# A change to a kernel

A Trainium2 kernel in raw Bass. Each change is traced through the code before it is run; then its result is given, and at the end why.

## The inputs

From the reference program:

~~~python
D_MODEL = 1024
BATCH = 1
SEQ = 512
DEPTH = 2
DEC_BATCH = 8
DEC_SEQ = 1
PAST_LEN = 1024
PAGE_SIZE = 128
N_MIXERS = 2
N_GLA_LAYERS = (DEPTH + 1) // 2
N_NSA_LAYERS = DEPTH // 2
D_FF = 4 * D_MODEL
EPS = 1e-6
GLA_HEADS = 4
GLA_DK_TOT = D_MODEL // 2
GLA_DV_TOT = D_MODEL
GLA_DK = GLA_DK_TOT // GLA_HEADS
GLA_DV = GLA_DV_TOT // GLA_HEADS
GLA_GATE_RANK = 16
GLA_TAU = 16.0
GLA_CHUNK = 64
GLA_IN = 2 * GLA_DK_TOT + 2 * GLA_DV_TOT + GLA_GATE_RANK
NSA_HEADS = 16
NSA_KV_HEADS = 4
NSA_GROUP = NSA_HEADS // NSA_KV_HEADS
HEAD_DIM = D_MODEL // NSA_HEADS
NSA_QD = NSA_HEADS * HEAD_DIM
NSA_KVD = NSA_KV_HEADS * HEAD_DIM
NSA_IN = NSA_QD + 6 * NSA_KVD + 3 * NSA_HEADS
L_CMP = 32
CMP_STRIDE = 16
CMP_HIDDEN = 4 * HEAD_DIM
L_SLC = 64
SLC_RATIO = L_SLC // CMP_STRIDE
N_SEL = 16
WINDOW = 512
NSA_QBLOCK = 64
ROT_DIM = HEAD_DIM // 4
ROPE_THETA = 500000.0
kernel_name = 'gla_nsa_hybrid_step'
~~~

The reference program's inputs, by name, type and shape:

~~~text
x_prompt: float32 [1, 512, 1024]
x_sample: float32 [8, 1, 1024]
state_gla: float32 [1, 8, 4, 128, 256]
cache_k_cmp: float32 [1, 80, 128, 4, 64]
cache_v_cmp: float32 [1, 80, 128, 4, 64]
cache_k_slc: float32 [1, 80, 128, 4, 64]
cache_v_slc: float32 [1, 80, 128, 4, 64]
cache_k_win: float32 [1, 8, 512, 4, 64]
cache_v_win: float32 [1, 8, 512, 4, 64]
page_table: int32 [8, 8]
norm_mix: float32 [2, 1024]
norm_mlp: float32 [2, 1024]
mlp_up: float32 [2, 1024, 4096]
mlp_down: float32 [2, 4096, 1024]
gla_w_in: float32 [1, 1024, 3088]
gla_w_gate2: float32 [1, 16, 512]
gla_b_gate: float32 [1, 512]
gla_g_out: float32 [1, 256]
gla_w_out: float32 [1, 1024, 1024]
nsa_w_in: float32 [1, 1024, 2608]
nsa_b_gate: float32 [1, 48]
nsa_g_q: float32 [1, 64]
nsa_g_k: float32 [1, 3, 64]
nsa_g_kcmp: float32 [1, 64]
nsa_cmp_pe: float32 [1, 2, 32, 64]
nsa_cmp_w1: float32 [1, 2, 32, 64, 256]
nsa_cmp_b1: float32 [1, 2, 256]
nsa_cmp_w2: float32 [1, 2, 256, 64]
nsa_w_out: float32 [1, 1024, 1024]
~~~

## The kernel

This version passes the check below. Parts that the changes do not touch are left out, as marked.

~~~python
import numpy as np
import concourse.bass as bass
from concourse import mybir
from contextlib import ExitStack
F32 = mybir.dt.float32
F32R = mybir.dt.float32r
BF16 = mybir.dt.bfloat16
I32 = mybir.dt.int32
ALU = mybir.AluOpType
ACT = mybir.ActivationFunctionType
AX = mybir.AxisListType
D = 1024
NP = 512
NS = 8
# ... lines 15 to 19 left out
TT = NP // 128
# ... lines 21 to 27 left out
HD = 64
KV, GQ = 4, 4
# ... lines 30 to 32 left out
CS = 16
# ... lines 34 to 38 left out
HH = PAST // CS
# ... lines 40 to 42 left out
PST = 5
# ... lines 44 to 48 left out
PANELS = 4
BLOCKS = 2 * DC
# ... lines 51 to 69 left out
def trunk(nc, ins, outs):
    ctx = ExitStack()
    with ctx:
# ... lines 73 to 174 left out
        kvt = carve("kvt", 5 * 12 * 128).rearrange("p (t n) -> p t n", t=5)
# ... lines 176 to 198 left out
        rows16 = [cols("hT", 0, 4096), W(0, 4096)]
# ... lines 200 to 202 left out
        xt_raw = [cols("lq", 768 * b, 768) for b in range(2)]
        ws_raw = [cols("lq", 1536 + 256 * b, 256) for b in range(2)]
        xt_high = [part(f"xt_high{b}", at["kvt"][0] + 1536 * 2 * b, 768) for b in range(3)]
        xt_rest = [part(f"xt_rest{b}", start, 768)
                   for b, start in enumerate((at["kvt"][0] + 1536, at["kvt"][0] + 1536 * 3, wk + 4352))]
        xt_part = [xt_high, xt_rest]
        st2 = W(10 * T, 1024).rearrange("p (s n) -> p s n", s=2)
        hid = W(10 * T + 1024, 1024).rearrange("p (c m n) -> p c m n", c=2, n=HH)
# ... lines 211 to 260 left out
        full = [sem(f"full{s}") for s in range(4)] + [sem("full_out_bank"), sem("full_cmp_bank")]
# ... lines 262 to 319 left out
        nsa_small_in = sem("nsa_small_in")
# ... lines 321 to 330 left out
        kv_out = sem("kv_out")
        cmp_out = sem("cmp_out")
# ... lines 333 to 335 left out
        rows_in = [sem(f"rows_in{p}") for p in range(2)]
        st_copied = sem("st_copied")
        xt_odd_high_ready, xt_dif_rest_ready = sem("xt_odd_high_ready"), sem("xt_dif_rest_ready")
# ... lines 339 to 357 left out
        full_mm = sem("full_mm")
# ... lines 359 to 379 left out
        def product(name, s):
            assert name not in turn
            turn[name] = (s, count[s])
            count[s] += 1
# ... lines 384 to 409 left out
        for what, n in GLA_STEPS:
# ... lines 411 to 418 left out
        chunks = [("kv", j) for j in KV_FIRST] + [("q", c) for c in range(DC)] + [("kv", j) for j in KV_LAST]
        kv_turned = {j: n + 1 for n, j in enumerate(KV_FIRST + KV_LAST)}
        is_roped = [kind == "q" or j in ROPED for kind, j in chunks]
        turned = [sum(is_roped[:n]) for n in range(len(chunks) + 1)]
        def steps():
            for n in range(len(chunks) + 3):
                if n < len(chunks):
                    yield "z", n
                if 0 <= n - 2 < len(chunks) and is_roped[n - 2]:
                    yield "sw", n - 2
                if 0 <= n - 1 < len(chunks) and is_roped[n - 1]:
                    yield "nm", n - 1
                if n >= len(chunks) and n < len(chunks) + 2:
                    yield ("gt", "gates")[n - len(chunks)], 0
                if 0 <= n - 3 < len(chunks) and chunks[n - 3][0] == "kv":
                    yield "tok", n - 3
# ... lines 435 to 471 stand in the diff
                n_act += 1
                copied[r, sp] = n_act
# ... lines 474 to 479 stand in the diff
                split_into[r, sp] = (n_act, n_dve)
            elif what == "g" and r % 5 < 4:
                n_hid += 2
            elif what == "ge":
                n_hid += 1
                hid_count[r] = n_hid
        def middle_bank(r):
            return slot[2 + r % 2][:, 1, :]
        def tokens_of(r):
            return (512, 768) if r % 5 < 4 else (128, 128)
        for what, r, sp in compression_steps():
# ... lines 491 to 497 stand in the diff
                product((what, r), 3)
        UNITS = DC * 2 * TT
        GROUPS = UNITS // 8
        def attention_steps():
            yield "prep", 0
            yield "rest", 0
            yield "cs", 0
            yield "cw", 0
            for u in range(UNITS + LAG + 1):
                j = u // 8 + 1
                if u < UNITS:
                    yield "s", u
                if u % 8 == 1 and j < GROUPS:
                    yield "prep", j
# ... lines 512 to 526 left out
        for what, n in attention_steps():
# ... lines 528 to 551 left out
        def where(name, i=None, n=0):
            if i is None:
                return turn[name]
            slots, base, per = turn[name]
            s = n % len(slots)
            return slots[s], i * per + (base[s] + n // len(slots))
        def claim(eng, name, i=None, n=0):
            s, k = where(name, i, n)
            if not isinstance(k, int) or k > 0:
                eng.wait_ge(free[s], k)
            return slot[s], full[s]
        def await_product(eng, name, i=None, n=0):
            s, k = where(name, i, n)
            eng.wait_ge(full[s], k + 1)
# ... lines 566 to 576 left out
        KV_OUT, CMP_OUT = 16 * 6, 16 * 6
# ... lines 578 to 597 left out
        def _(sp):
# ... lines 599 to 637 left out
            def rows_out(i):
                sp.wait_ge(kvt_ready, kv_turned[2 * i + 1])
                for o, src in ((4 + 2 * i, kvt[:, 0:TT, 256 * i:256 * i + 256]),
                               (5 + 2 * i, kvt[0:NS, TT, 256 * i:256 * i + 256])):
                    if o % 2 == 0:
                        dst = outs[o].rearrange("l o (t p) k d -> p (l o t) (k d)", p=128)
                    else:
                        dst = outs[o].rearrange("l b o k d -> (l b) (o k d)")
                    sp.dma_start(dst, src).then_inc(cmp_out if i < 3 else kv_out, 16)
            load_tiles(TILE_FF0, 16)
            for t in range(TILE_NSA_IN, TILE_NSA_OUT):
                load_tile(t, t % 2)
                if t == TILE_NSA_IN + 1:
                    sp.wait_ge(x_ready, X_FF0)
                    sp.dma_start(wgate.rearrange("p c n -> p (c n)"), ins["wgate"]).then_inc(nsa_small_in, 16)
                    sp.dma_start(w2.rearrange("p k c n -> p (k c n)"), ins["w2"]).then_inc(nsa_small_in, 16)
                    sp.dma_start(pages, ins["pages"]).then_inc(nsa_small_in, 16)
# ... lines 655 to 660 stand in the diff
                    sp.wait_ge(tile_used[1], (TILE_NSA_OUT - 1) // 2)
                else:
                    sp.wait_ge(w1_sum_rest_ready, 24)
                    sp.wait_ge(pe_sum_ready, 1)
                sp.dma_start(w1.rearrange("p j n -> p (j n)"), ins["w1"][kv, :, :]).then_inc(w1_in, 16)
# ... lines 666 to 677 stand in the diff
                sp.wait_ge(full[n % 2], where(("s", n))[1] + 1)
            for g in range(2):
                win_load("k_win", g, win_keys[g], win_in[2])
            sp.wait_ge(no_ready, GROUPS)
# ... lines 682 to 696 left out
        def _(pool):
# ... lines 698 to 715 left out
            def gla_weights_rest(n):
# ... lines 717 to 719 left out
                nc.gpsimd.tensor_tensor(gw_rest2[:, t % 2, :, columns], ring[:, t % 2, :, columns], high.bitcast(F32),
                                        ALU.subtract).then_inc(gw_rest_ready, 1)
# ... lines 722 to 731 left out
            def out_weights_rest(n):
                s, columns = (TILE_GLA_OUT + n // 4) % 2, slice(128 * (n % 4), 128 * (n % 4) + 128)
                pool.wait_ge(ow_high_ready, n + 1)
                nc.gpsimd.tensor_tensor(gw_rest2[:, s, :, columns], ring[:, s, :, columns],
                                        go_high_w[n % 4][:, :, :].bitcast(F32), ALU.subtract).then_inc(ow_rest_ready, 1)
# ... lines 737 to 741 left out
            for what, n in GLA_STEPS:
                if what == "db":
                    decay_keys(n)
                elif what == "st":
                    pool.wait_ge(st_ready, n + 1)
                    pool.dma_start(outs[2].rearrange("l b h k v -> (l b h) k v")[n, :, :],
                                   sT[:, n % 2, TT - 1, :]).then_inc(gs_out[n % 2], 16)
                elif what == "nr":
# ... lines 750 to 757 left out
            for n in range(1, DC):
                out_weights_rest(n)
            def gather(dst, cache, g, s):
                pool.indirect_dma_start(out=dst, out_offset=None, in_=ins[cache],
# ... lines 762 to 772 stand in the diff
                    nc.gpsimd.tensor_tensor(pw_part[0][1][:, :, 0:48], wgate, pw_part[0][0][:, :, 0:48].bitcast(F32),
                                            ALU.subtract).then_inc(pw_rest_ready, 1)
                    return
                t = TILE_NSA_IN + n // 4
                high, rest = projection_parts(n)
                nc.gpsimd.tensor_tensor(rest[:, :, :], ring[:, t % 2, :, 128 * (n % 4):128 * (n % 4) + 128],
                                        high[:, :, :].bitcast(F32), ALU.subtract).then_inc(pw_rest_ready, 1)
# ... lines 780 to 785 left out
            for c in range(DC // 2):
                pool.wait_ge(mixed_high_ready, DC + c + 1)
                nc.gpsimd.tensor_tensor(u_part[1][:, c, :], hT[:, c, :], u_part[0][:, c, :].bitcast(F32),
                                        ALU.subtract).then_inc(mixed_rest_ready[0], 1)
            for what, n in steps():
                if what == "z" and n + 2 <= len(chunks):
                    projection_rest(n + 2)
                    if n == 6:
# ... lines 794 to 796 left out
                        rows_load(0)
                elif what == "sw":
                    pool.wait_ge(full[where(("sw", n))[0]], where(("sw", n))[1] + 1)
# ... lines 800 to 828 stand in the diff
                for a in range(2):
                    rows = pst[:, n % PST, a, 0:w]
                    last = nc.gpsimd.tensor_scalar(rows, rows, small[:, 8 * (n % 4) + 6 + a:8 * (n % 4) + 7 + a], None, ALU.mult)
                last.then_inc(p_ready, 1)
            pool.wait_ge(full_mm, 80)
            for what, n in attention_steps():
                if what == "prep":
# ... lines 836 to 838 left out
                    if n == GROUPS - 2:
                        gather(slc_rows[0], "k_slc", 0, slc_in[0])
                    elif n == GROUPS - 1:
                        pool.wait_ge(w1_in, 48)
                        gather(slc_rows[1], "k_slc", 1, slc_in[1])
# ... lines 844 to 847 left out
            pool.wait_ge(full[1], where(("s", UNITS - 1))[1] + 1)
            pool.wait_ge(full[0], where(("s", UNITS - 2))[1] + 1)
# ... lines 850 to 856 left out
            nc.gpsimd.memset(cols("nq", 0, (CS + RT + 2) * 128), 0.0).then_inc(prob_zero, 1)
# ... lines 858 to 860 left out
            for n in range(DC):
                s, columns = (TILE_NSA_OUT + n // 4) % 2, slice(128 * (n % 4), 128 * (n % 4) + 128)
                pool.wait_ge(ow_high_ready, DC + n + 1)
                nc.gpsimd.tensor_tensor(gw_rest2[:, s, :, columns], ring[:, s, :, columns],
                                        no_high_w[n % 4][:, :, :].bitcast(F32), ALU.subtract).then_inc(ow_rest_ready, 1)
            pool.wait_ge(y_ready, 2 * DC)
            pool.dma_start(outs[0].rearrange("o (t p) n -> p (o t) n", p=128), yout).then_inc(y_out, 16)
            pool.dma_start(outs[1].rearrange("b o n -> b (o n)"), youts).then_inc(y_out, 16)
# ... lines 869 to 871 left out
            pool.wait_ge(kv_out, KV_OUT)
# ... lines 873 to 875 left out
        def _(act):
# ... lines 877 to 904 left out
            for c in range(DC):
# ... lines 906 to 910 left out
                if c == 4:
                    act.wait_ge(gla_small_in, 48)
                    nc.scalar.activation(wgr_part[0][:, :, :], wgr, ACT.Copy).then_inc(wgr_high_ready, 1)
# ... lines 914 to 918 left out
            for n in range(GH):
                act.wait_ge(full[where(("gq", n))[0]], where(("gq", n))[1] + 1)
# ... lines 921 to 927 left out
            for n in range(GH):
                act.wait_ge(full[where(("gk", n))[0]], where(("gk", n))[1] + 1)
# ... lines 930 to 944 left out
            for n in range(20):
# ... lines 946 to 949 left out
                rows = 128 if t < TT else NS
# ... lines 951 to 1056 left out
            def projection_high(n):
# ... lines 1058 to 1066 left out
                nc.scalar.activation(projection_parts(n)[0][:, :, :], ring[:, t % 2, :, 128 * (n % 4):128 * (n % 4) + 128],
                                     ACT.Copy).then_inc(pw_high_ready, 1)
            def nsa_out_weights_high(n):
                nc.scalar.activation(no_high_w[n % 4][:, :, :], ring[:, (TILE_NSA_OUT + n // 4) % 2, :,
                                                                    128 * (n % 4):128 * (n % 4) + 128],
                                     ACT.Copy).then_inc(ow_high_ready, 1)
            def feed_forward(layer, x_before):
                base = TILE_FF1 if layer else TILE_FF0
                def weights_high(i, k):
# ... lines 1076 to 1078 left out
                    nc.scalar.activation(w_part[k % 4][0][:, :, :], ring[:, s, :, 128 * (k % 4):128 * (k % 4) + 128],
                                         ACT.Copy).then_inc(w_high_ready, 1)
# ... lines 1081 to 1083 left out
                else:
                    act.wait_ge(kv_out, KV_OUT)
                for c in range(DC):
# ... lines 1087 to 1096 left out
                    nc.scalar.activation(h_part[0][:, c, :], gx2[:, c % 2, :], ACT.Copy).then_inc(h_high_ready, 1)
# ... lines 1098 to 1100 left out
                def panel(i, last):
                    for n in range(BLOCKS):
                        ps, fr = await_product(act, ("ff", layer), i, n)
                        done = i * DC + (PANELS * DC * layer + n + 1)
                        if n < DC:
# ... lines 1106 to 1108 left out
                            act.wait_ge(relu_ready, done)
# ... lines 1110 to 1114 left out
                        if n < DC:
                            act.wait_ge(usq_ready, done)
# ... lines 1117 to 1125 left out
            for c in range(DC):
                act.wait_ge(h_ready, DC + c + 1)
                nc.scalar.activation(u_part[0][:, c, :], hT[:, c, :], ACT.Copy).then_inc(mixed_high_ready, 1)
# ... lines 1129 to 1137 left out
            for n, (kind, j) in enumerate(chunks):
# ... lines 1139 to 1143 left out
                nc.scalar.activation(halves(z4[:, n % 4, :]), tok(ps), ACT.Copy).then_inc(z_ready, 1)
# ... lines 1145 to 1153 left out
            nc.scalar.activation(halves(z4[0:48, 0, :]), tok(ps)[0:48, :, :], ACT.Copy).then_inc(z_ready, 1)
# ... lines 1155 to 1159 left out
            for what, r, sp in compression_steps():
                kv, g = r // 5, r % 5
                rows_turned = (8 if g < 4 else 2) * HH
                if what == "x":
                    if g == 0:
                        if sp == 0:
                            act.wait_ge(w1_in, 16 * (kv + 2))
# ... lines 1167 to 1186 stand in the diff
                        act.wait_ge(xt_odd_high_ready, copied[r, sp])
                    act.sem_inc(free[where(("xt2", r, sp))[0]], 1)
# ... lines 1189 to 1195 stand in the diff
                        act.wait_ge(full[3], where(("c", r - 1))[1] + 1)
                    middle = middle_bank(r).rearrange("p (c j) -> p c j", c=2)
                    nc.scalar.activation(hid.rearrange("p c m n -> p c (m n)").rearrange("p c (j x) -> p c j x", x=2),
                                         middle.unsqueeze(3).to_broadcast([128, 2, 256, 2]), ACT.Copy).then_inc(hid_ready, 1)
                elif what == "ge":
                    ps, fr = await_product(act, ("hid", r))
                    act.wait_ge(bias_ready, kv + 1)
                    if g < 4:
                        act.wait_ge(hid_ready, hid_count[r] - 1)
                        act.sem_inc(fr, 1)
                    else:
                        act.wait_ge(full[3], where(("c", r - 1))[1] + 1)
                    for c in range(2):
                        h2 = hid[:, c, :, :].rearrange("p m n -> p (m n)")[:, 0:rows_turned]
# ... lines 1210 to 1212 left out
                    if g == 4:
                        act.wait_ge(hid_ready, hid_count[r])
# ... lines 1215 to 1224 left out
                elif what == "cn":
                    ps, fr = await_product(act, ("cn", r))
# ... lines 1227 to 1243 left out
            for what, n in exps_behind():
                if what == "prep":
                    p, t = n // 4, n % 4
                    q = slice(128 * t, 128 * t + 128)
                    if n == 0:
                        act.wait_ge(full_mm, 80)
# ... lines 1250 to 1252 left out
                    for e in range(2):
                        for half in (e, 1 - e):
                            nc.scalar.activation(ks_high[e][64 * half:64 * half + 64, p, :, q],
                                                 nk[64 * e:64 * e + 64, p::2, q], ACT.Copy).then_inc(ks_high_ready, 1)
# ... lines 1257 to 1259 left out
                elif what == "s":
# ... lines 1261 to 1265 left out
                    if n >= PST:
                        act.wait_ge(full[2], where(("t", n - PST))[1] + 1)
# ... lines 1268 to 1274 left out
                elif what == "t":
                    t = unit(n)[1]
                    ps, fr = await_product(act, ("t", n))
                    if n == 0:
                        act.wait_ge(kv_out, KV_OUT)
                        act.wait_ge(cmp_out, CMP_OUT)
                    if n >= 4:
                        act.wait_ge(pv_done, n // 2 - 1)
                    nc.scalar.activation(ptt[n % 4][:, 0:t + 1, :, :].rearrange("p k a q -> p a k q"),
                                         ps[:, :, 0:128 * (t + 1)].rearrange("p a (k q) -> p a k q", q=128),
                                         ACT.Copy).then_inc(pt_ready, 1)
                    act.wait_ge(pt_ready, n + 1)
                    act.sem_inc(fr, 1)
                elif what == "ct":
# ... lines 1289 to 1291 left out
                    nc.scalar.activation(pct[:, n % 2, :, :], ps[:, 0, 0:256].rearrange("p (e q) -> p e q", e=2),
                                         ACT.Copy).then_inc(pct_ready, 1)
# ... lines 1294 to 1342 left out
        def _(dve):
# ... lines 1344 to 1555 left out
            def weights_rest(layer, i, k):
                base = TILE_FF1 if layer else TILE_FF0
                s = (base + k // 4) % 2
                done = i * BLOCKS + (PANELS * BLOCKS * layer + k + 1)
# ... lines 1560 to 1562 left out
                if k % 4 == 3:
                    dve.wait_ge(w_rest_ready, done)
                    dve.sem_inc(tile_used[s], 1)
            def feed_forward(layer, before):
# ... lines 1567 to 1570 left out
                def panel(i, last):
                    for n in range(BLOCKS):
                        ps, fr = await_product(dve, ("ff", layer), i, n)
                        if n < DC:
                            u = usq2[:, n % 2, :]
                            done = i * DC + (PANELS * DC * layer + n + 1)
                            dve.wait_ge(relu_ready, done)
# ... lines 1578 to 1587 left out
                        if n < DC:
                            dve.wait_ge(u_high_ready, done)
                            nc.vector.tensor_tensor(u_part[1][:, n, :], u, u_part[0][:, n, :].bitcast(F32),
                                                    ALU.subtract).then_inc(u_rest_ready, 1)
# ... lines 1592 to 1599 left out
            for c in range(DC // 2, DC):
                dve.wait_ge(mixed_high_ready, DC + c + 1)
                nc.vector.tensor_tensor(u_part[1][:, c, :], hT[:, c, :], u_part[0][:, c, :].bitcast(F32),
                                        ALU.subtract).then_inc(mixed_rest_ready[1], 1)
# ... lines 1604 to 1606 left out
            dve.wait_ge(nsa_small_in, 48)
# ... lines 1608 to 1620 left out
            for what, n in steps():
# ... lines 1622 to 1636 left out
                elif what == "tok":
                    ps, fr = await_product(dve, ("tok", n))
                    nc.vector.tensor_copy(kvt[:, 0:TT, 128 * j:128 * j + 128], ps[:, 0, :].rearrange("p (t n) -> p t n", t=TT))
                    nc.vector.tensor_copy(kvt[0:NS, TT, 128 * j:128 * j + 128], ps[0:NS, 1, 0:128]).then_inc(kvt_ready, 1)
# ... lines 1641 to 1649 left out
            for x in xt_raw:
                link(nc.vector.tensor_copy(x[:, 766:768], cols("zerosb", 0, 2)))
            dve.wait_ge(cmp_out, CMP_OUT)
            link(nc.vector.memset(kcz, 0.0))
            for what, r, sp in compression_steps():
                kv, g = r // 5, r % 5
# ... lines 1656 to 1660 left out
                    dve.wait_ge(bias_ready, r + 1)
                    dve.sem_inc(fr, 1)
                elif what == "x":
                    if g == 0:
# ... lines 1665 to 1672 stand in the diff
                            if j == 0:
                                if of:
                                    dve.wait_ge(bias_ready, 1)
                                ins_ = nc.vector.tensor_scalar(pe_sum, w1[:, j, :], column, None, ALU.mult)
                            else:
                                ins_ = nc.vector.scalar_tensor_tensor(pe_sum, w1[:, j, :], column, pe_sum, ALU.mult, ALU.add)
                            link(ins_)
                        if sp == (6 if r == 1 else 7):
                            dve.sem_inc(pe_sum_ready, 1)
# ... lines 1682 to 1690 stand in the diff
                        nc.vector.tensor_tensor(w1_part[1][:, sp::8, :], w1[:, sp::8, :],
                                                w1_part[0][:, sp::8, :].bitcast(F32), ALU.subtract).then_inc(w1_sum_rest_ready, 1)
                        dve.wait_ge(w1_high_ready, 16 * kv + 2 * sp + 2)
# ... lines 1694 to 1711 stand in the diff
                elif what == "cn":
                    w = 252 if g < 4 else 2 * NBP
                    reciprocal_root(kcr[:, 0:w])
                    for p in range(2):
# ... lines 1716 to 1725 left out
                elif what == "c" and kv == 1:
# ... lines 1727 to 1744 left out
            for what, n in attention_steps():
                if what == "prep":
                    p, t, x = n // 4, n % 4, n % 2
                    q = slice(128 * t, 128 * t + 128)
                    if n == 0:
                        dve.wait_ge(full_mm, 80)
                    elif n >= 2:
                        dve.wait_ge(full[1], where(("s", 8 * n - 9))[1] + 1)
                        dve.wait_ge(full[0], where(("s", 8 * n - 10))[1] + 1)
# ... lines 1754 to 1757 left out
                    for e in range(2):
                        own, other = slice(64 * e, 64 * e + 64), slice(64 - 64 * e, 128 - 64 * e)
                        nc.vector.tensor_tensor(qs[other, x, e, :, :], nq[own, 4 * p:4 * p + 4, q],
                                                qs[own, x, e, :, :].bitcast(F32), ALU.subtract).then_inc(qk_ready, 1)
                elif what == "rest":
# ... lines 1763 to 1765 left out
                    for e in range(2):
                        own = slice(64 * e, 64 * e + 64)
                        nc.vector.tensor_tensor(ks_rest[e][own, p, :, q], nk[own, p::2, q],
                                                ks_high[e][own, p, :, q].bitcast(F32), ALU.subtract).then_inc(qk_ready, 1)
                elif what == "cs":
# ... lines 1771 to 1776 left out
                    if n:
                        dve.wait_ge(full[CMP_BANK], where(("ct", n - 1))[1] + 1)
                    nc.vector.tensor_tensor(pcs, sc, spread(cw[0]), ALU.subtract).then_inc(c_diff, 1)
# ... lines 1780 to 1913 left out
        def _(pe):
# ... lines 1915 to 1977 left out
            for n in range(20):
# ... lines 1979 to 1981 left out
                rows = 128 if t < TT else NS
# ... lines 1983 to 2105 left out
            for what, n in steps():
# ... lines 2107 to 2126 left out
                elif what == "gates":
                    pe.wait_ge(z_ready, len(chunks) + 1)
                    ps, fu = claim(pe, ("gates", 0))
                    for t in range(5):
                        rows = 128 if t < TT else NS
                        last = nc.tensor.transpose(ps[0:rows, 0, 48 * t:48 * t + 48], z4[0:48, 0, 128 * t:128 * t + rows],
                                                   ident[0:48, 0:48])
                    last.then_inc(fu, 1)
                else:
                    if is_roped[n]:
                        pe.wait_ge(roped, turned[n] + 1)
                    pe.wait_ge(z_ready, n + 1)
                    src = nk[:, {4: 0, 5: 1, 8: 2, 9: 3}[j], :] if j in (4, 5, 8, 9) else z4[:, n % 4, :]
                    ps, fu = claim(pe, ("tok", n))
                    for t in range(TT):
                        nc.tensor.transpose(ps[:, 0, 128 * t:128 * t + 128], src[:, 128 * t:128 * t + 128], ident)
                    nc.tensor.transpose(ps[0:NS, 1, 0:128], src[:, NP:T], ident).then_inc(fu, 1)
            for what, r, sp in compression_steps():
                kv, g = r // 5, r % 5
                nr, nb, seqs = (128, NB, 2) if g < 4 else (NP // CS, NBP, 1)
                hr = nr // seqs
                w = seqs * nb
                if what == "pb":
                    pe.wait_ge(pe_sum_ready, r + 1)
                    ps, fu = claim(pe, ("pb", r))
                    for c in range(2):
                        last = mm(ps[:, 0, c:c + 1], pe_sum[:, 128 * c:128 * c + 128], C("tri")[:, 127:128],
# ... lines 2154 to 2167 stand in the diff
                            psh, fuh = claim(pe, ("hid", r))
                        pe.wait_ge(xt_dif_rest_ready, split_into[r, sp][1])
                        if g == 0:
                            pe.wait_ge(w1_sum_rest_ready, 24 * kv + 3 * sp + 3)
                    if g == 4:
                        half = int(what == "mb")
                        for wp, xp in terms:
                            last = mm(psh[:, 0, 0:256], xt_part[xp][b][:, half:half + 128],
                                      w1_part[wp][:, 8 * half + sp, :], start=sp == 0 and half == 0 and wp == xp,
                                      stop=sp == 7 and half == 1 and wp == 1)
                    elif what == "ma":
                        for c in range(2):
                            for half in range(2):
                                for wp, xp in terms:
                                    last = mm(psh[:, c, 256 * half:256 * half + 256],
# ... lines 2183 to 2186 left out
                    else:
                        for c in range(2):
                            for wp, xp in terms:
                                last = mm(middle_bank(r)[:, 256 * c:256 * c + 256], ws_part[wp][:, sp, 128 * c:128 * c + 128],
                                          xt_part[xp][b][:, 0:256], start=sp == 0 and c == 0 and wp == xp,
                                          stop=sp == 7 and wp == 1, skip_group_check=True)
# ... lines 2193 to 2199 stand in the diff
                    pe.wait_ge(hid_rows_ready, kv + 1)
                    for c in range(2):
                        last = nc.tensor.transpose(slot[s][:, 1, 128 * c:128 * c + 128], hid_rows[:, 128 * c:128 * c + 128], ident)
                    last.then_inc(full[s], 1)
                elif what == "c":
                    hid_of = lambda c: hid[:, c, :, :].rearrange("p m n -> p (m n)")[:, 0:KV * nr]\
                        .rearrange("p (m n) -> p m n", n=hr)
                    pe.wait_ge(hid_ready, hid_count[r])
                    ps, fu = claim(pe, ("c", r))
                    if kv == 0:
                        for h in range(KV):
# ... lines 2211 to 2303 left out
            def turn_keys(m):
# ... lines 2305 to 2313 left out
                src = (win_keys[g] if half == 2 else slc_rows[g]).rearrange("q (s x) -> q s x", x=256)
# ... lines 2315 to 2446 left out
def kernel(**inputs):
# ... lines 2448 to 2472 left out
    rows16 = lambda c: c[0].reshape(-1, CS * KV * HD)
# ... lines 2474 to 2499 left out
    outs = [nc.dram_tensor(f"out_{i:02d}", s, F32, kind="ExternalOutput").ap() for i, s in enumerate(shapes)]
# ... lines 2501 to 2503 left out
~~~

## The check

Each version is built for the chip and then run in the instruction-level simulator with its race detector on. The run must end, and the outputs must be finite and agree with the reference within bounds. A version can fail by a data race, a semaphore race, a deadlock, NaN or inf, wrong values, a read of memory that it has not written, or a refusal by the build. The simulator fills memory that was never written with NaN and refuses most reads of bytes that still belong to an earlier tile.

## Change 1, to the kernel above

~~~diff
--- before.py
+++ after.py
@@ -435,37 +435,52 @@
         product(("ms", 2), 2)
         for what, n in steps():
             product((what, n), {"z": n % 2, "nm": 2, "sw": 3, "tok": 3, "gt": 0, "gates": 1}[what])
+        def group_places(full, prompt):
+            for sp in range(3):
+                yield full, sp
+            for sp in range(5):
+                yield prompt, sp
+                yield full, 3 + sp
+            for sp in range(5, 8):
+                yield prompt, sp
+        PLACES = [(r, sp) for r in range(3) for sp in range(8)] + list(group_places(3, 4)) + \
+                 [(r, sp) for r in range(5, 8) for sp in range(8)] + list(group_places(8, 9))
+        place = {at_: i for i, at_ in enumerate(PLACES)}
+        CACHED = [0, 1, 2, 3, 5, 6, 7, 8]
         def compression_steps():
             def tail(what, r):
                 if what != "cn" or r < 5:
                     yield what, r, 0
-            tails = {10: [(0, "g")], 16: [(0, "ge")], 18: [(0, "c"), (1, "g")], 20: [(0, "cn")],
-                     19: [(1, "ge")], 22: [(1, "c")], 24: [(1, "cn")]}
-            for done in range(2, 9):
-                for sp, what in ((2, "g"), (3, "ge"), (4, "c"), (6, "cn")):
-                    tails[8 * done + 8 + sp] = [(done, what)]
-            for i in range(80):
-                r, sp = i // 8, i % 8
+            tails = {10: [(0, "g")], 16: [(0, "ge")], 18: [(0, "c"), (1, "g")], 19: [(1, "ge")], 20: [(0, "cn")],
+                     22: [(1, "c")], 24: [(1, "cn")], 26: [(2, "g")], 27: [(2, "ge")], 28: [(2, "c")], 30: [(2, "cn")],
+                     40: [(3, "g")], 41: [(3, "ge")], 42: [(3, "c"), (4, "hc")], 44: [(3, "cn"), (4, "ht")],
+                     45: [(4, "ge")], 46: [(4, "c")], 48: [(4, "cn")], 50: [(5, "g")], 51: [(5, "ge")], 52: [(5, "c")],
+                     58: [(6, "g")], 59: [(6, "ge")], 60: [(6, "c")], 66: [(7, "g")], 67: [(7, "ge")], 68: [(7, "c")],
+                     79: [(8, "g")]}
+            for i, (r, sp) in enumerate(PLACES):
                 yield "x", r, sp
+                if i + 1 < len(PLACES) and PLACES[i + 1][0] % 5 == 4:
+                    yield "st", *PLACES[i + 1]
                 if i:
-                    yield "xs", (i - 1) // 8, (i - 1) % 8
+                    yield "xs", *PLACES[i - 1]
                 if i >= 2:
-                    yield "ma", (i - 2) // 8, (i - 2) % 8
-                if (r, sp) in ((1, 7), (6, 1)):
+                    yield "ma", *PLACES[i - 2]
+                if i in (15, 49):
                     yield "pb", r // 5, 0
-                if r == 5 and sp == 2:
-                    yield "ht", 4, 0
                 for done, what in tails.get(i, ()):
                     yield from tail(what, done)
                 if i >= 2:
-                    yield "mb", (i - 2) // 8, (i - 2) % 8
+                    yield "mb", *PLACES[i - 2]
             yield "xs", 9, 7
-            for sp in (6, 7):
-                yield "ma", 9, sp
-                yield "mb", 9, sp
-            for what in ("ht", "ge", "c"):
+            yield "ma", 9, 6
+            yield "mb", 9, 6
+            yield "ge", 8, 0
+            yield "ma", 9, 7
+            yield "c", 8, 0
+            yield "mb", 9, 7
+            for what in ("hc", "ht", "ge", "c"):
                 yield what, 9, 0
-        copied, split_from, split_into, hid_count = {}, {}, {}, {}
+        copied, split_from, split_into, hid_count, st_count = {}, {}, {}, {}, {}
         n_act = n_dve = n_hid = 0
         for what, r, sp in compression_steps():
             if what == "x":
@@ -474,6 +489,9 @@
                 if r % 5 < 4:
                     n_dve += 1
                     split_from[r, sp] = n_dve
+            elif what == "st":
+                n_act += 1
+                st_count[r, sp] = n_act
             elif what == "xs":
                 n_act += 1
                 n_dve += 1
@@ -491,7 +509,7 @@
             if what == "pb":
                 product(("pb", r), 2)
             elif what == "x":
-                product(("xt2", r, sp), 2 + sp % 2)
+                product(("xt2", r, sp), 2 + place[r, sp] % 2)
             elif what == "ma" and sp == 0:
                 product(("hid", r), r % 2)
             elif what in ("c", "cn"):
@@ -655,6 +673,10 @@
                     sp.dma_start(x_rows, xT.rearrange("p c t -> p (c t)")).then_inc(w1_in, 16)
                 for i in {TILE_NSA_OUT - 2: (0, 1, 2), TILE_NSA_OUT - 1: (4,)}.get(t, ()):
                     rows_out(i)
+            def prompt_rows(kv):
+                src = outs[4 + 2 * kv].rearrange("l o (n q t) k d -> q (l o n) t (k d)", q=4, t=4)
+                for q in range(4):
+                    sp.dma_start(kvt[32 * q:32 * q + 32, 0:4, 1024:1280], src[q, :, :, :]).then_inc(nsa_small_in, 16)
             assert (TILE_NSA_OUT - 1) % 2 == 0
             for kv in range(2):
                 if kv == 0:
@@ -666,12 +688,17 @@
                 if kv == 0:
                     rows_out(3)
                     rows_out(5)
+                    sp.wait_ge(kv_out, KV_OUT)
+                    sp.wait_ge(cmp_out, CMP_OUT)
+                    prompt_rows(0)
             sp.wait_ge(gates_ready, 1)
             for o in range(2):
                 sp.dma_start(gate_rows[o, :, :, :].rearrange("p g x -> g p x"),
                              gates[o:NS:2, TT, :].rearrange("b (p x) -> b p x", p=2)).then_inc(gates_saved, 16)
             sp.wait_ge(gates_saved, 32)
             sp.dma_start(gs, gate_rows[:, :, :, :].rearrange("o p g (h j) -> (o p g h) j", j=3)).then_inc(gs_in, 16)
+            sp.wait_ge(xt_odd_high_ready, st_count[4, 7])
+            prompt_rows(1)
             def win_load(cache, g, rows, s):
                 sp.dma_start(rows, ins[cache][2 * g:2 * g + 2, :].rearrange("b (n f) -> (b n) f", n=HH)).then_inc(s, 16)
             for n in (UNITS - 1, UNITS - 2):
@@ -762,11 +789,8 @@
                                         in_offset=bass.IndirectOffsetOnAxis(ap=rows_of[:, g:g + 1], axis=0)).then_inc(s, 16)
             def rows_load(r):
                 kv, g = r // 5, r % 5
-                if g < 4:
-                    gather(rows16[r % 2], "k_cmp" if kv == 0 else "v_cmp", g, rows_in[r % 2])
-                else:
-                    src = outs[4 + 2 * kv].rearrange("l o (n s) k d -> (l o n) (s k d)", s=CS)
-                    pool.dma_start(rows16[r % 2][0:NP // CS, :], src).then_inc(rows_in[r % 2], 16)
+                k = CACHED.index(r)
+                gather(rows16[k % 2], "k_cmp" if kv == 0 else "v_cmp", g, rows_in[k % 2])
             def projection_rest(n):
                 pool.wait_ge(pw_high_ready, n + 1)
                 if n == len(chunks):
@@ -800,29 +824,26 @@
                     nc.gpsimd.tensor_tensor(z4[:, n % 4, :], z4[:, n % 4, :], C("cos"), ALU.mult).then_inc(cos_ready, 1)
                 elif what == "gt":
                     pool.wait_ge(full[where(("gt", 0))[0]], where(("gt", 0))[1] + 1)
-            for r in range(10):
-                nr = 128 if r % 5 < 4 else NP // CS
-                pool.wait_ge(rows_in[r % 2], 16 * (r // 2 + 1))
-                rows = rows16[r % 2][0:nr, :].rearrange("p (s k d) -> p k s d", s=CS, k=KV)
+            for k, r in enumerate(CACHED):
+                pool.wait_ge(rows_in[k % 2], 16 * (k // 2 + 1))
+                rows = rows16[k % 2].rearrange("p (s k d) -> p k s d", s=CS, k=KV)
                 for sp in range(8):
-                    if r or sp > 1:
-                        r0, sp0 = (r, sp - 2) if sp > 1 else (r - 1, sp + 6)
-                        pool.wait_ge(full[2 + sp % 2], where(("xt2", r0, sp0))[1] + 1)
+                    i = place[r, sp]
+                    if i >= 2:
+                        pool.wait_ge(full[2 + i % 2], where(("xt2", *PLACES[i - 2]))[1] + 1)
                     if (r, sp) == (0, 2):
                         pool.wait_ge(roped, turned[len(chunks)])
                         pool.wait_ge(full[where(("gates", 0))[0]], where(("gates", 0))[1] + 1)
                         rows_load(1)
-                    nc.gpsimd.tensor_copy(st2[0:nr, sp % 2, :].rearrange("p (k s d) -> p k s d", k=KV, s=2),
+                    nc.gpsimd.tensor_copy(st2[:, i % 2, :].rearrange("p (k s d) -> p k s d", k=KV, s=2),
                                           rows[:, :, 2 * sp:2 * sp + 2, :]).then_inc(st_copied, 1)
                 if r == 7:
                     pool.wait_ge(kc_ready, 5)
                     pool.wait_ge(bias_ready, 2)
                     nc.gpsimd.memset(vcz, 0.0).then_inc(vcz_lq_zero, 1)
-                if r + 2 < 10:
-                    pool.wait_ge(st_copied, 8 * r + 8)
-                    if r + 2 == 4:
-                        pool.wait_ge(cmp_out, CMP_OUT)
-                    rows_load(r + 2)
+                if k + 2 < len(CACHED):
+                    pool.wait_ge(st_copied, 8 * k + 8)
+                    rows_load(CACHED[k + 2])
             def scale_rows(n):
                 w = 128 * (unit(n)[1] + 1)
                 pool.wait_ge(weight_ready, n + 1)
@@ -1167,20 +1188,27 @@
                             if kv == 0:
                                 act.wait_ge(full[0], where(("gt", 0))[1] + 1)
                         if kv:
-                            act.wait_ge(full_mm, 8 * (r - 1) + sp + 1)
+                            act.wait_ge(full_mm, place[4, sp] + 1)
                         nc.scalar.activation(w1_part[0][:, sp::8, :], w1[:, sp::8, :], ACT.Copy).then_inc(w1_high_ready, 1)
                     ps, fr = await_product(act, ("xt2", r, sp))
-                    if 8 * r + sp >= 2:
-                        i = 8 * r + sp - 2
-                        act.wait_ge(xt_dif_rest_ready, split_into[i // 8, i % 8][1])
+                    i = place[r, sp]
+                    if i >= 2:
+                        act.wait_ge(xt_dif_rest_ready, split_into[PLACES[i - 2]][1])
                     odd = ps[:, 0, 1:512:2] if g < 4 else ps[:, 0, 0:128]
-                    nc.scalar.activation(xt_raw[sp % 2][:, 0:256 if g < 4 else 128], odd, ACT.Copy)\
+                    nc.scalar.activation(xt_raw[i % 2][:, 0:256 if g < 4 else 128], odd, ACT.Copy)\
                         .then_inc(xt_odd_high_ready, 1)
                     if g == 0:
                         act.wait_ge(w1_sum_rest_ready, 24 * kv + 3 * sp + 1)
                         nc.scalar.activation(ws_part[0][:, sp, :], ws_raw[sp % 2], ACT.Copy).then_inc(w1_high_ready, 1)
+                elif what == "st":
+                    i, q = place[r, sp], 32 * (sp // 2)
+                    act.wait_ge(nsa_small_in, 48 + 64 * (kv + 1))
+                    act.wait_ge(full[2 + i % 2], where(("xt2", *PLACES[i - 2]))[1] + 1)
+                    rows = kvt[q:q + 32, 2 * (sp % 2):2 * (sp % 2) + 2, 1024:1280]
+                    nc.scalar.activation(st2[0:32, i % 2, :].rearrange("p (k s d) -> p k s d", k=KV, s=2),
+                                         rows.rearrange("p s (k d) -> p k s d", k=KV), ACT.Copy).then_inc(xt_odd_high_ready, 1)
                 elif what == "xs":
-                    i = 8 * r + sp
+                    i = place[r, sp]
                     if g < 4:
                         act.wait_ge(xt_dif_rest_ready, split_from[r, sp])
                     else:
@@ -1189,7 +1217,7 @@
                     if i >= 3:
                         act.wait_ge(full_mm, i - 2)
                     w = tokens_of(r)[1]
-                    nc.scalar.activation(xt_high[i % 3][:, 0:w], xt_raw[sp % 2][:, 0:w], ACT.Copy).then_inc(xt_odd_high_ready, 1)
+                    nc.scalar.activation(xt_high[i % 3][:, 0:w], xt_raw[i % 2][:, 0:w], ACT.Copy).then_inc(xt_odd_high_ready, 1)
                 elif what == "g" and g < 4:
                     await_product(act, ("hid", r))
                     if r:
@@ -1665,8 +1693,8 @@
                         dve.wait_ge(w1_in, 16 * (kv + 2))
                         nc.vector.tensor_tensor(ws_raw[sp % 2], w1[:, sp, :], w1[:, sp + 8, :], ALU.add)\
                             .then_inc(w1_sum_rest_ready, 1)
-                    if r in (1, 4) and (r, sp) != (1, 7):
-                        of = r // 4
+                    if r in (1, 3) and (r, sp) != (1, 7):
+                        of = r // 3
                         dve.wait_ge(w1_in, 16 * (of + 2))
                         for j in (range(16 * sp // 7, 16 * (sp + 1) // 7) if r == 1 else (2 * sp, 2 * sp + 1)):
                             column = P("cmp_pe")[:, 16 * of + j:16 * of + j + 1]
@@ -1682,9 +1710,9 @@
                     if g < 4:
                         ps = slot[where(("xt2", r, sp))[0]]
                         dve.wait_ge(xt_odd_high_ready, copied[r, sp])
-                        odd = xt_raw[sp % 2][:, 0:256]
-                        nc.vector.tensor_tensor(xt_raw[sp % 2][:, 256:512], ps[:, 0, 0:512:2], odd, ALU.subtract)
-                        nc.vector.tensor_tensor(xt_raw[sp % 2][:, 512:767], ps[:, 0, 2:512:2], odd[:, 0:255], ALU.subtract)\
+                        raw = xt_raw[place[r, sp] % 2]
+                        nc.vector.tensor_tensor(raw[:, 256:512], ps[:, 0, 0:512:2], raw[:, 0:256], ALU.subtract)
+                        nc.vector.tensor_tensor(raw[:, 512:767], ps[:, 0, 2:512:2], raw[:, 0:255], ALU.subtract)\
                             .then_inc(xt_dif_rest_ready, 1)
                     if g == 0:
                         dve.wait_ge(w1_high_ready, 16 * kv + 2 * sp + 1)
@@ -1694,18 +1722,18 @@
                         nc.vector.tensor_tensor(ws_part[1][:, sp, :], ws_raw[sp % 2],
                                                 ws_part[0][:, sp, :].bitcast(F32), ALU.subtract).then_inc(w1_sum_rest_ready, 1)
                 elif what == "xs":
-                    i, w = 8 * r + sp, tokens_of(r)[1]
+                    i, w = place[r, sp], tokens_of(r)[1]
                     dve.wait_ge(xt_odd_high_ready, split_into[r, sp][0])
-                    nc.vector.tensor_tensor(xt_rest[i % 3][:, 0:w], xt_raw[sp % 2][:, 0:w],
+                    nc.vector.tensor_tensor(xt_rest[i % 3][:, 0:w], xt_raw[i % 2][:, 0:w],
                                             xt_high[i % 3][:, 0:w].bitcast(F32), ALU.subtract).then_inc(xt_dif_rest_ready, 1)
                 elif what == "g" and g < 4:
                     dve.wait_ge(hid_ready, hid_count[r] - 2)
                     sums = hid.rearrange("p c m n -> p c (m n)").rearrange("p c (j x) -> p c j x", x=2)
                     ends = slot[where(("hid", r))[0]].rearrange("p c (x j) -> p c j x", x=2)
                     nc.vector.tensor_tensor(sums, ends, sums, ALU.add).then_inc(hid_ready, 1)
-                elif what == "ht":
+                elif what == "hc":
                     hidden = slot[where(("hid", r))[0]]
-                    dve.wait_ge(full_mm, 8 * r + 8)
+                    dve.wait_ge(full_mm, place[r, 7] + 1)
                     if r == 9:
                         dve.wait_ge(full[0], where(("hid", 4))[1] + 1)
                     nc.vector.tensor_copy(hid_rows, hidden[:, 0, 0:256]).then_inc(hid_rows_ready, 1)
@@ -2154,14 +2182,18 @@
                                   start=True, stop=True)
                     last.then_inc(fu, 1)
                 elif what == "x":
-                    pe.wait_ge(st_copied, 8 * r + sp + 1)
+                    if g < 4:
+                        pe.wait_ge(st_copied, 8 * CACHED.index(r) + sp + 1)
+                    else:
+                        pe.wait_ge(xt_odd_high_ready, st_count[r, sp])
                     ps, fu = claim(pe, ("xt2", r, sp))
                     for h in range(KV):
-                        last = nc.tensor.transpose(ps[:, 0, nr * h:nr * h + nr], st2[0:nr, sp % 2, 128 * h:128 * h + 128],
+                        last = nc.tensor.transpose(ps[:, 0, nr * h:nr * h + nr],
+                                                   st2[0:nr, place[r, sp] % 2, 128 * h:128 * h + 128],
                                                    ident[0:nr, 0:nr])
                     last.then_inc(fu, 1)
                 elif what in ("ma", "mb"):
-                    b = (8 * r + sp) % 3
+                    b = place[r, sp] % 3
                     terms = ((0, 0), (0, 1), (1, 0))
                     if what == "ma":
                         if sp == 0:
@@ -2193,7 +2225,7 @@
                     if what == "mb":
                         last.then_inc(full_mm, 1)
                     if what == "mb" and sp == 7 and g < 4:
-                        pe.wait_ge(full_mm, 8 * r + 8)
+                        pe.wait_ge(full_mm, place[r, 7] + 1)
                         pe.sem_inc(fuh, 1)
                 elif what == "ht":
                     s, k = where(("hid", r))
~~~

### Trace

1. The hunks in order.
   - Schedule: `group_places`, `PLACES`, `place`, `CACHED`, a new `tails` table, new steps `st` and `hc`, and a new ending.
   - Counts: `st` adds one to `n_act` and fills `st_count`. `xt2` now takes slot `2 + place % 2`.
   - SP: `prompt_rows(kv)` issues 4 DMAs from `outs[4 + 2*kv]` into `kvt[..., 0:4, 1024:1280]` on `nsa_small_in`.
   - Pool: `rows_load` and the `st2` copies run over `CACHED` only.
   - Act: `w1_part` wait by place, `xt_raw[i % 2]`, and a new `st` branch writing `st2[0:32, i % 2]`.
   - DVE: `pe_sum` for kv 1 moves from r 4 to r 3, raw buffers go by place, `ht` becomes `hc`.
   - PE: `x` waits on `st_copied` or `xt_odd_high_ready`, `b = place % 3`, and the `full_mm` wait goes by place.

2. `PLACES` by hand. Places 0..23 are r 0..2. Then 24,25,26 = (3,0),(3,1),(3,2); 27=(4,0), 28=(3,3), 29=(4,1), 30=(3,4), 31=(4,2), 32=(3,5), 33=(4,3), 34=(3,6), 35=(4,4), 36=(3,7), 37..39=(4,5..7). Places 40..63 are r 5..7. Groups 8 and 9 interleave over 64..79 in the same pattern. Groups 3 and 4 are now open together, which did not happen before.

3. Does the prompt staging overwrite live data? `xt_high[b]` starts at kvt + 3072b with width 768, and `xt_rest[0..1]` at kvt + 1536 and + 4608, also 768 wide. A kvt row is 1536 wide, so they touch columns 0..767 only. Columns 1024:1280 are a source of `rows_out(4)`, which `sp.wait_ge(kv_out, KV_OUT)` covers: i = 3, 4, 5 give 6 DMAs, 96. The DRAM source written by `rows_out(0)` is covered by `cmp_out` at 96. Closed for kv 0. For kv 1, `sp.wait_ge(xt_odd_high_ready, st_count[4, 7])` stands after Act's last staging read of group 4. Closed.

4. `st` counts. Three earlier DMAs give 48 and each `prompt_rows` gives 64, so the waits are 112 and 176, all of the increments issued by then. Layout: q = sp//2 and t = 2*(sp%2) select tokens 4q+t, which are 2sp and 2sp+1. Before writing slot i % 2, Act waits for the transpose of place i-2; for (4,0), i = 27, that is place 25, already issued by PE. Pool waits likewise before place 28. PE waits on `st_count[4,0]` before reading. Closed.

5. `w1_part` reload for kv 1: `act.wait_ge(full_mm, place[4, sp] + 1)`. Is (3, sp) always before (4, sp)? sp 0: 24 < 27; sp 4: 30 < 35; sp 7: 36 < 39. Closed. `pe_sum` at r 3 waits for `w1_in` 48, whose load needs `w1_sum_rest_ready` 24 and `pe_sum_ready` 1, both from groups 0 and 1. Closed.

6. Slots of `hid`: r % 2, so group 3 uses slot 1 and group 4 slot 0. hid(4) is claimed at `ma (4,0)`, i = 29; `ge (2)` stands at i = 27. Claim order is sound: hid(3) at i = 26, hid(4) at 29, hid(5) at 42.

7. PE state between the steps. The claim reads:
   `if what == "ma":` / `if sp == 0:` / `psh, fuh = claim(pe, ("hid", r))`.
   `psh` and `fuh` are plain Python names, one pair for all groups. Are they chosen again for each r? The only assignment in the branch is under `sp == 0`. Lines 2183 to 2186, left out, are the tail of the `mm(psh[:, c, ...` call, and the remaining lines of the branch show no other.
   - i = 26: `ma (3,0)`, psh = slot 1, fuh = full[1].
   - i = 27, 28: `ma (3,1)`, `ma (3,2)` into slot 1.
   - i = 29: `ma (4,0)`, psh = slot 0, fuh = full[0].
   - i = 30: `ma (3,3)` writes `psh[:, c, 256*half:...]`, now slot 0.
   - i = 32, 34, 36, 38: (3,4) to (3,7) also go into slot 0.
   Group 3 loses five of its eight terms, and group 4's partial sum in slot 0 bank 0 is mixed with them. The middle product goes by `middle_bank(r)` and is unaffected.

8. The semaphore that goes with it. At i = 38, `mb (3,7)`: `if what == "mb" and sp == 7 and g < 4:` gives `pe.sem_inc(fuh, 1)`, with `fuh` = full[0]. hid(3)'s turn lies on full[1], and group 3's signal is never posted there.

9. Who waits for it? At i = 40, `tails[40] = [(3, "g")]`. Act runs `await_product(act, ("hid", r))` with r = 3, a wait for full[1] >= k + 1. Each earlier product on slot 1 posts its own increment, leaving full[1] at k. Could a later product on slot 1 supply it? The next claim there is hid(5) at i = 42, and it waits for free[1], which `ge (3)` at i = 41 on Act would give. Act is stopped in `g (3)` ahead of it. PE then stops at that claim, or at an earlier wait on Act. DVE's `g (3)` waits for `hid_ready` from Act's copy. This is a closed cycle, independent of timing.

10. Does anything fail before it? The misplaced matmuls enter slot 0 after the claim at i = 29, which waited for Act's release after `ge (2)`; that release follows the DVE sums through `hid_ready`. All writers of slot 0 at that time are PE, whose matmuls complete in program order by the Trainium skill's TensorE page. So no cross-engine race appears. Slot 0 bank 1 receives flagless accumulation over hid(2)'s old data: by the skill's PSUM page the bits are still set, so it adds finite numbers rather than reading NaN. The wrong sums reach no output, since Act never passes `g (3)`. Whether the hidden arguments of that `mm` draw a group check cannot be seen.

11. Remaining places. Groups 8 and 9 have the same fault from `ma (9,0)` on. `hc (4)` waits for full_mm 40, which is correct for place 39, but it stands behind DVE's blocked `g (3)`. Pool's `rows_load(CACHED[k + 2])` alternates by k, and its count 16*(k//2+1) agrees.

12. Weighing. The stale `psh`/`fuh` pair is certain on every schedule. Its numerical damage comes first in time but is silent; the missing increment of full[1] stops Act, then PE and DVE. The forecast is a deadlock at group 3's `g` step. A lesser possibility is a refusal of accumulation into the wrong bank.

Verdict before the run: it deadlocks (chance of passing: 3 in 100).

### Result

The version deadlocked.

~~~text
DeadlockException: Deadlock detected!
simulate(): machine quiescent with 29 timeline(s) still parked — deadlock:
  core 0 I-13181: parked on SemWait { wait: SyncWait { sync_type: semaphore, id: 108, ant_name: Some("free2"), wait_mode: sem_ge_imm, wait_value: Some(76), wait_reg: None }, receive_overhead_ns: 29 }
  core 0 I-2217: parked on SemWait { wait: SyncWait { sync_type: semaphore, id: 101, ant_name: Some("full1"), wait_mode: sem_ge_imm, wait_value: Some(57), wait_reg: None }, receive_overhead_ns: 4 }
  core 0 I-223: parked on SemWait { wait: SyncWait { sync_type: semaphore, id: 101, ant_name: Some("full1"), wait_mode: sem_ge_imm, wait_value: Some(92), wait_reg: None }, receive_overhead_ns: 0 }
  core 0 I-5323: parked on SemWait { wait: SyncWait { sync_type: semaphore, id: 211, ant_name: Some("hid_ready"), wait_mode: sem_ge_imm, wait_value: Some(10), wait_reg: None }, receive_overhead_ns: 7 }
[cut]
~~~

## Trying a fix

Step 7 found it; steps 8 and 9 give the stall. `hid_ready` at 10 is DVE's wait in `g (3)` (`hid_count[3]` is 12), `full1` at 57 likely Act's there, and `free2` at 76 likely the earlier wait that stops PE. The pair must follow `r` at each step.

~~~diff
--- before.py
+++ after.py
@@ -2195,4 +2195,6 @@
                 elif what in ("ma", "mb"):
                     b = place[r, sp] % 3
+                    hid_slot = where(("hid", r))[0]
+                    psh, fuh = slot[hid_slot], full[hid_slot]
                     terms = ((0, 0), (0, 1), (1, 0))
                     if what == "ma":
~~~

Every `ma` and `mb` now takes its group's own slot, in groups 3 and 4 and in 8 and 9 alike. `mb (3,7)` posts to `full[1]`; the claim at sp 0 still waits for the free count. No count changes. The risk is a fault behind the stall: a left-out line that still counts `8 * r + sp` or ten loads, or memory shared with the staging columns. The printed counts and slot turns agree, so a pass is more likely than not. Chance of passing: 82 in 100.

The patched version passed the check.

The run confirms that groups 3 and 4, and 8 and 9, complete interleaved with right values and no race; the patched version was not run on a chip. The patch cures the fault: each `ma` and `mb` takes its own group's slot and semaphore. It adds no wait and gives up nothing of the change. No other printed line needs mending. The two readings marked likely, of `full1` and `free2`, remain guesses.

## Why change 1 failed

The deciding rule comes from the code: a wait ends only when the semaphore it names is incremented, and a Python name set only at a group's first step serves later steps only while no other group sets it in between.

Before the change, order protected these lines: each group's eight `ma`/`mb` pairs ended before the next group's claim. A chip would hang too, since the instruction stream itself holds the wrong increment (not run).

The trace in hindsight. The forecast was right, and steps 7 to 9 decided it. Recounted, places 24 to 39, `ma (4,0)` at i = 29, `mb (3,7)` at i = 38 and the five lost terms hold.

The result settles the doubt in step 10 whether a group check would refuse the kernel first: the simulator ran and reported the deadlock. Step 7 leaned on the left-out lines 2183 to 2186, and the pass of the patched version bears out its reading. The second site in step 11, from `ma (9,0)`, is the same fault, and the patched version removes it as well.

To carry over. When a change interleaves groups that used to run one after another, check every builder variable that is set only at a group's first step and used at its later ones, both for the buffer it names and for the semaphore it raises.
